# A change to a kernel

A Trainium2 kernel in Tile for eight cores. Each change is traced through the code before it is run; then its result is given, and at the end why.

## The inputs

From the reference program:

~~~python
D_MODEL = 1024
BATCH = 1
SEQ = 512
DEPTH = 1
N_HEADS = 8
N_KV = 2
GQ = N_HEADS // N_KV
HD = 64
Q_WIDTH = N_HEADS * HD
KV_WIDTH = N_KV * HD
WINDOW = 128
BLK = 128
N_FGROUPS = 4
FG_DIM = 128
F_WIDTH = N_FGROUPS * FG_DIM
N_BUCKETS = 32
MAX_DIST = 128
D_FF = 2816
EPS = 1e-6
NEG = -1e30
IN_WIDTH = Q_WIDTH + 2 * KV_WIDTH + F_WIDTH + 2 * D_MODEL
kernel_name = "hybrid_window_gqa_fnet_gated_macaron"
_drawn_inputs = setup_float32
def setup_float32(seed: int = 0) -> dict:
    key = jax.random.key(0)
    ks = jax.random.split(key, 20)
    f32 = jnp.float32
    def w(k, shape, fan_in):
        return jax.random.normal(k, shape, f32) * (fan_in ** -0.5)
    def gain(k, shape):
        return 1.0 + 0.02 * jax.random.normal(k, shape, f32)
    return {
        "x": jax.random.normal(ks[0], (BATCH, SEQ, D_MODEL), f32),
        "g_ffn1": gain(ks[1], (DEPTH, D_MODEL)),
        "w_up1": w(ks[2], (DEPTH, D_MODEL, 2 * D_FF), D_MODEL),
        "w_down1": w(ks[3], (DEPTH, D_FF, D_MODEL), D_FF),
        "g_mix": gain(ks[4], (DEPTH, D_MODEL)),
        "w_in": w(ks[5], (DEPTH, D_MODEL, IN_WIDTH), D_MODEL),
        "b_gate": 0.01 * jax.random.normal(ks[6], (DEPTH, 2 * D_MODEL), f32),
        "sink": 0.5 * jax.random.normal(ks[7], (DEPTH, N_HEADS), f32),
        "rel_bias": 0.5 * jax.random.normal(ks[8], (N_BUCKETS, N_HEADS), f32),
        "w_branch_a": w(ks[9], (DEPTH, Q_WIDTH, D_MODEL), Q_WIDTH),
        "w_branch_b": w(ks[10], (DEPTH, F_WIDTH, D_MODEL), F_WIDTH),
        "w_out": w(ks[11], (DEPTH, D_MODEL, D_MODEL), D_MODEL),
        "g_ffn2": gain(ks[12], (DEPTH, D_MODEL)),
        "w_up2": w(ks[13], (DEPTH, D_MODEL, 2 * D_FF), D_MODEL),
        "w_down2": w(ks[14], (DEPTH, D_FF, D_MODEL), D_FF),
        "g_final": gain(ks[15], (D_MODEL,)),
    }
def setup_float32(seed=0):
    import zlib
    import numpy as np
    out = dict(_drawn_inputs(seed))
    spreads = {}
    factors = {'g_ffn1': 6.11,
     'g_mix': 7.208,
     'b_gate': 64.0,
     'sink': 8.0,
     'g_ffn2': 7.717,
     'g_final': 8.168}
    for name, (base, spread) in spreads.items():
        noise = np.random.default_rng([zlib.crc32(name.encode()), seed]).standard_normal(out[name].shape)
        drawn = base * np.exp(spread * noise) if base else spread * noise
        out[name] = __import__('jax').numpy.asarray(drawn.astype(out[name].dtype))
    for name, factor in factors.items():
        out[name] = (out[name] * factor).astype(out[name].dtype)
    return out
def setup_inputs():
    return {k: jnp.asarray(v).astype(jnp.bfloat16) for k, v in setup_float32(0).items()}
~~~

## The kernel

This version passes the check below.

~~~python
import numpy as np
import ml_dtypes
import concourse.bass as bass
import concourse.tile as tile
from concourse import mybir
BF = mybir.dt.bfloat16
F32 = mybir.dt.float32
F16 = mybir.dt.float16
I32 = mybir.dt.int32
MAGIC = float(0x5F204000)
RS_R1, RS_B, RS_C0, RS_C3 = 2.0172807434242364, -1.3375883791519332, 1.765450589203098, -0.6877953664671215
ACT = mybir.ActivationFunctionType
ALU = mybir.AluOpType
AX = mybir.AxisListType
ENG = mybir.EngineType
ALL = ("core_a", "core_b", "hbm")
EPS = 1e-6
HID = 352
UPW = 2 * HID
ACTN = {(0, 1), (-1, 0), (-1, 1), (-1, 2), (-1, 3), (0, 2), (0, 3), (1, 0), (1, 1), (1, 2), (1, 3), (2, 1), (2, 2)}
def input_shard_spec():
    return {
        "w_down1": (None, ALL, None),
        "w_down2": (None, ALL, None),
        "w_branch_a": (None, None, ALL),
        "w_branch_b": (None, None, ALL),
        "w_out": (None, ALL, None),
    }
def _constants():
    p = np.arange(128)
    ident = np.eye(128)
    ones = np.full((128, 128), 1.0 / 1024)
    sel = (p[:, None] % 16 == np.arange(16)[None, :]).astype(np.float64)
    ang = 2 * np.pi * np.outer(p, p) / 128
    one = np.ones((128, 64))
    epsr = np.zeros((128, 128))
    epsr[0] = np.float32(EPS).astype(ml_dtypes.bfloat16).astype(np.float64)
    epsr[1] = EPS - epsr[0]
    cst = np.concatenate([ident, ones, 0.5 * sel, epsr, one, np.cos(ang), np.sin(ang), ident[::-1]], axis=1)
    s = np.arange(512)
    k1 = np.arange(257)
    k2 = np.arange(1, 256)
    a1 = 2 * np.pi * (np.outer(s, k1) % 512) / 512
    a2 = 2 * np.pi * (np.outer(s, k2) % 512) / 512
    dft = np.concatenate([np.cos(a1), np.sin(a2)], axis=1) / 256.0
    dft = dft.reshape(4, 128, 512).transpose(1, 0, 2).reshape(128, 2048)
    rel = np.arange(512) - 255
    n = np.abs(rel)
    half, max_exact = 16, 8
    n_safe = np.maximum(n, 1).astype(np.float32)
    large = max_exact + (np.log(n_safe / max_exact) / np.log(128 / max_exact) * (half - max_exact)).astype(np.int32)
    large = np.minimum(large, half - 1)
    bucket = (rel > 0).astype(np.int32) * half + np.where(n < max_exact, n, large)
    onehot = np.zeros((33, 512))
    for i in range(512):
        if n[i] <= 128:
            onehot[bucket[i], i] = 1.0
        else:
            onehot[32, i] = -1e30
    bf = lambda a: np.ascontiguousarray(a.astype(np.float32)).astype(ml_dtypes.bfloat16)
    return bf(cst), bf(dft), bf(onehot)
def kernel(tc, ins, outs):
    nc = tc.nc
    out = outs[0]
    cst_np, dft_np, oh_np = _constants()
    cst_d = nc.inline_tensor(cst_np, name="cst_tab")
    dft_d = nc.inline_tensor(dft_np, name="dft_tab")
    oh_d = nc.inline_tensor(oh_np, name="oh_tab")
    sync, act, dve, pe, pool = nc.sync, nc.scalar, nc.vector, nc.tensor, nc.gpsimd
    pid = sync.partition_id()
    from contextlib import ExitStack
    with ExitStack() as es:
        sb = es.enter_context(tc.sbuf_pool(name="sb", bufs=1))
        wk = es.enter_context(tc.sbuf_pool(name="wk", bufs=2))
        dr = es.enter_context(tc.tile_pool(name="dr", bufs=1, space=bass.MemoryType.DRAM))
        psA = es.enter_context(tc.psum_pool(name="psA", bufs=4))
        psD = es.enter_context(tc.psum_pool(name="psD", bufs=2))
        psS = es.enter_context(tc.psum_pool(name="psS", bufs=2))
        def mm_tile():
            return psA.tile([128, 512], F32, name="mm")
        def dn_tile():
            return psD.tile([128, 512], F32, name="dn")
        def sm_tile():
            return psS.tile([128, 512], F32, name="sm")
        xloc = sb.tile([64, 1024], BF, name="xloc")
        cst = sb.tile([128, 464], BF, name="cst")
        trg = sb.tile([128, 384], BF, name="trg")
        ident, ones = cst[:, 0:128], cst[:, 128:256]
        sel50, epsr, one = cst[:, 256:272], cst[0:2, 272:400], cst[0:2, 400:464]
        cosd, sind = trg[:, 0:128], trg[:, 128:256]
        g1b = sb.tile([8, 128], BF, name="g1b")
        gb = sb.tile([24, 128], BF, name="gb")
        gbg = sb.tile([2, 128], BF, name="gbg")
        wu = [sb.tile([128, 8 * UPW + 32], BF, name=f"wu{l}") for l in range(2)]
        wd = [sb.tile([128, 3, 1024], BF, name=f"wd{l}") for l in range(2)]
        wqk = sb.tile([128, 8, 128], BF, name="wqk")
        wvf = sb.tile([128, 8, 128], BF, name="wvf")
        wg = sb.tile([128, 2, 8, 128], BF, name="wg")
        wba = sb.tile([64, 8, 128], BF, name="wba")
        wbb = sb.tile([128, 4, 128], BF, name="wbb")
        wo = sb.tile([128, 1024], BF, name="wo")
        dft = sb.tile([128, 4, 512], BF, name="dft")
        oh = sb.tile([33, 512], BF, name="oh")
        rb = sb.tile([33, 1], BF, name="rb")
        skb = sb.tile([1, 1], BF, name="skb")
        scr = dr.tile([1, 512], BF, name="scr")
        bias = sb.tile([128, 384], BF, name="bias")
        brev = sb.tile([128, 384], BF, name="brev")
        w_in = ins["w_in"][0]
        def UPIECE(l, k, i, gated=False):
            v = wu[l][:, 0 : 8 * UPW].rearrange("p (c k f) -> p c k f", c=8, k=2)
            src = ins["w_up1" if l == 0 else "w_up2"][0].rearrange("(c p) (k f) -> p c k f", p=128, k=2)
            sl = slice(4 * i, 4 * i + 4)
            if gated:
                gate(v[0:1, 4 * i, k, 0:1])
            sync.dma_start(out=v[:, sl, k], in_=src[:, sl, k, bass.ds(pid * HID, HID)])
        def load_down(l, w):
            sync.dma_start(out=wd[l][:, 0:2, :], in_=w[0, 0:256].rearrange("(c p) f -> p c f", p=128))
            sync.dma_start(out=wd[l][0:96, 2, :], in_=w[0, 256:352])
        def load_in(dst, start, n):
            sync.dma_start(out=dst, in_=w_in[:, bass.ds(start, n)].rearrange("(c p) f -> p c f", p=128))
        def gate(t):
            dve.memset(t, 0.0)
        act.dma_start(out=cst[:], in_=cst_d[:, 0:464])
        act.dma_start(out=g1b[:], in_=ins["g_ffn1"][0].rearrange("(c p) -> c p", p=128))
        xr = ins["x"][0].rearrange("(j r) d -> j r d", j=4)
        sync.dma_start(out=xloc[:], in_=xr[:, bass.ds(pid * 16, 16), :])
        UPIECE(0, 0, 0)
        UPIECE(0, 0, 1)
        UPIECE(0, 1, 0)
        def SMALL():
            for i, g in enumerate(("g_mix", "g_ffn2", "g_final")):
                src = ins[g][0] if len(ins[g].shape) == 2 else ins[g][:]
                sync.dma_start(out=gb[8 * i : 8 * i + 8, :], in_=src.rearrange("(c p) -> c p", p=128))
            bg = ins["b_gate"][0].rearrange("(k r p) -> k r p", k=2, p=128)
            sync.dma_start(out=gbg[:], in_=bg[:, bass.ds(pid, 1), :].rearrange("k r p -> (k r) p"))
            sync.dma_start(out=rb[0:32, :], in_=ins["rel_bias"][:, bass.ds(pid, 1)])
            sync.dma_start(out=skb[:], in_=ins["sink"][:, bass.ds(pid, 1)])
            sync.dma_start(out=oh[:], in_=oh_d[:, :])
        def LOADS1():
            gate(wd[0][0:1, 0, 0:1])
            load_down(0, ins["w_down1"])
            sync.dma_start(out=trg[:], in_=cst_d[:, 464:848])
            sync.dma_start(out=wbb[:], in_=ins["w_branch_b"][0].rearrange("(c p) f -> p c f", p=128))
            SMALL()
            load_in(wqk[:, :, 0:64], pid * 64, 64)
            load_in(wqk[:, :, 64:128], (pid // 4) * 64 + 512, 64)
            load_in(wvf[:, :, 0:64], (pid // 4) * 64 + 640, 64)
            load_in(wvf[:, :, 64:128], pid * 64 + 768, 64)
            for h in range(2):
                sync.dma_start(out=dft[:, 2 * h : 2 * h + 2].rearrange("p c k -> p (c k)"), in_=dft_d[:, 1024 * h : 1024 * h + 1024])
        def GPIECE(k, h):
            gate(wg[0:1, k, 4 * h, 0:1])
            start = pid * 128 + (1280 + 1024 * k)
            src = w_in[:, bass.ds(start, 128)].rearrange("(c p) f -> p c f", p=128)
            sync.dma_start(out=wg[:, k, 4 * h : 4 * h + 4], in_=src[:, 4 * h : 4 * h + 4])
        def APIECE():
            gate(wba[0:1, 0, 0:1])
            sync.dma_start(out=wba[:], in_=ins["w_branch_a"][0].rearrange("(c p) f -> p c f", p=64))
        def OPIECE():
            gate(wo[0:1, 0:1])
            sync.dma_start(out=wo[:], in_=ins["w_out"][0])
        def WPIECE(h):
            w = ins["w_down2"]
            gate(wd[1][0:1, h, 0:1])
            n = 96 if h == 2 else 128
            sync.dma_start(out=wd[1][0:n, h, :], in_=w[0, h * 128 : h * 128 + n])
        hsrc = [[sb.tile([128, 128], F16, name=f"hs{s}{j}") for j in range(4)] for s in range(3)]
        hall = [[sb.tile([128, 8, 8, 16], F16, name=f"ha{s}{j}") for j in range(4)] for s in range(3)]
        rc = [[sb.tile([128, 1024], BF, name=f"rc{s}{j}") for j in range(4)] for s in range(3)]
        rt = sb.tile([128, 512], BF, name="rt")
        rtall = sb.tile([128, 8, 512], BF, name="rtall")
        ot = [sb.tile([64, 128], BF, name=f"ot{n}") for n in range(4)]
        otall = [sb.tile([64, 8, 128], BF, name=f"oa{n}") for n in range(4)]
        yall = [sb.tile([128, 1024], BF, name=f"yall{j}") for j in range(4)]
        shared = [t[:] for s in range(3) for t in hall[s] + rc[s]] + [rtall[:]] + [t[:] for t in otall] + [t[:] for t in yall]
        cc = es.enter_context(tc.collective(replica_groups=[list(range(8))], shared_outs=shared, sems=40))
        semi = iter(cc.sems)
        def gather(dst, src, pat, dst_ap=None):
            s = next(semi)
            dst_ap = dst[:] if dst_ap is None else dst_ap
            n = cc.remote_dma_broadcast_einops(dst_ap, src, remote_sem=s, repeat=pat)
            cc.wait_inc(s, n, acquire=[dst_ap])
        def gatherh(dst, src):
            gather(dst, src[:], "R p f -> S p R f", dst_ap=dst[:].rearrange("p r c q -> p r (c q)"))
        def scatter(dst, src):
            s = next(semi)
            n = cc.remote_dma_broadcast_einops(dst[:], src[:], remote_sem=s, rearrange="R (S q) f -> S (R q) f")
            cc.wait_inc(s, n, acquire=[dst[:]])
        es.enter_context(tc.manual_schedule(engines={ENG.PE, ENG.Activation, ENG.DVE, ENG.Pool, ENG.SP}))
        gT = sb.tile([128, 34], F32, name="gT")
        xT = sb.tile([128, 8, 64], F32, name="xT")
        dve.memset(wu[0][:, 8 * UPW :], 0.0)
        dve.memset(wu[1][:, 8 * UPW :], 0.0)
        dve.memset(rb[32:33, :], 1.0)
        warm = sb.tile([128, 512], BF, name="warm")
        dve.memset(warm[:], 0.0)
        zr = sb.tile([128, 32], BF, name="zr")
        zx = sb.tile([64, 32], BF, name="zx")
        ssel = sb.tile([128, 4, 32], F32, name="ssel")
        gfin = sb.tile([128, 256], BF, name="gfin")
        yTs = [sb.tile([128, 8, 32], BF, name=f"yT{j}") for j in range(3)]
        for zt in [zr[:], zx[32:64, :], ssel[:], gfin[:]] + [t[:] for t in yTs]:
            dve.memset(zt, 0.0)
        dum = sb.tile([1, 2], F32, name="dum")
        dve.memset(dum[:], 1.0)
        def rsq(m, n, nm):
            r = wk.tile([128, n], F32, name=nm)
            act.activation(r[:], m, ACT.Abs_reciprocal_sqrt, scale=RS_C3 * RS_C3)
            return r
        def RSQLOAD():
            act.activation(dum[:, 1:2], dum[:, 0:1], ACT.Abs_reciprocal_sqrt)
        def SILULOAD():
            act.activation(dum[:, 1:2], dum[:, 0:1], ACT.Silu)
        def EXPLOAD():
            act.activation(dum[:, 1:2], dum[:, 0:1], ACT.Exp)
        def rsqrt(m, n, nm):
            y = wk.tile([128, n], F32, name=nm + "y")
            t = wk.tile([128, n], F32, name=nm + "t")
            q = wk.tile([128, n], F32, name=nm + "q")
            dve.tensor_scalar(y[:].bitcast(I32), m.bitcast(I32), -0.5, MAGIC, op0=ALU.mult, op1=ALU.add)
            dve.tensor_tensor(t[:], y[:], y[:], op=ALU.mult)
            dve.tensor_tensor(t[:], t[:], m, op=ALU.mult)
            dve.scalar_tensor_tensor(q[:], t[:], RS_B, t[:], op0=ALU.add, op1=ALU.mult)
            dve.scalar_tensor_tensor(y[:], t[:], RS_R1, y[:], op0=ALU.subtract, op1=ALU.mult)
            dve.scalar_tensor_tensor(y[:], q[:], RS_C0, y[:], op0=ALU.add, op1=ALU.mult)
            return y
        def warmup(n, w=512):
            junk = sm_tile()
            for _ in range(n):
                pe.matmul(junk[:, 0:w], lhsT=warm[:, 0:128], rhs=warm[:, 0:w], start=True, stop=True)
        RSQLOAD()
        warmup(6)
        t = sm_tile()
        pe.matmul(t[:, 0:8], lhsT=g1b[:], rhs=ident[0:8, 0:8], start=True, stop=True)
        act.activation(gT[:, 0:8], t[:, 0:8], ACT.Copy, scale=RS_C3)
        x0 = sm_tile()
        for c in range(8):
            pe.matmul(x0[:, c * 16 : c * 16 + 16], lhsT=xloc[0:16, c * 128 : c * 128 + 128], rhs=ident[0:16, 0:16], start=True, stop=True)
        x0v = x0[:, 0:128].rearrange("p (c t) -> p c t", c=8)
        sq00 = sb.tile([128, 8, 16], BF, name="sq00")
        act.activation(sq00[:], x0v, ACT.Square)
        xp = mm_tile()
        for c in range(8):
            pe.matmul(xp[:, c * 64 : c * 64 + 64], lhsT=xloc[:, c * 128 : c * 128 + 128], rhs=ident[0:64, 0:64], start=True, stop=True)
        xpv = xp[:].rearrange("p (c t) -> p c t", c=8)
        ss0 = sm_tile()
        pe.matmul(ss0[:, 0:16], lhsT=epsr, rhs=one[:, 0:16], start=True, stop=False)
        for c in range(8):
            pe.matmul(ss0[:, 0:16], lhsT=ones, rhs=sq00[:, c, :], start=False, stop=(c == 7))
        rs0 = rsq(ss0[:, 0:16], 16, "rn")
        sq0 = sb.tile([128, 8, 64], BF, name="sq0")
        act.activation(sq0[:], xpv, ACT.Square)
        g8 = gT[:, 0:8].unsqueeze(2)
        gx00 = sb.tile([128, 8, 16], F32, name="gx00")
        dve.tensor_tensor(gx00[:], x0v, g8.to_broadcast([128, 8, 16]), op=ALU.mult)
        def hmul(dst, gx, rsb, s, j):
            if (s, j) in ACTN:
                dve.scalar_tensor_tensor(dst, gx, -1.0, rsb, op0=ALU.mult, op1=ALU.mult)
            else:
                dve.tensor_tensor(dst, gx, rsb, op=ALU.mult)
        def hput(j, gx, rs):
            hmul(hsrc[0][j][:].rearrange("p (c q) -> p c q", c=8), gx, rs.unsqueeze(1).to_broadcast([128, 8, 16]), -1, j)
            gatherh(hall[0][j], hsrc[0][j])
        hput(0, gx00[:], rs0[:])
        UPIECE(0, 1, 1, gated=True)
        ssp = sm_tile()
        pe.matmul(ssp[:, 0:64], lhsT=epsr, rhs=one, start=True, stop=False)
        for c in range(8):
            pe.matmul(ssp[:, 0:64], lhsT=ones, rhs=sq0[:, c, :], start=False, stop=(c == 7))
        rsr = rsq(ssp[:, 0:64], 64, "r0")
        act.activation(xT[:], xpv, ACT.Copy)
        SILULOAD()
        gx0 = sb.tile([128, 8, 64], F32, name="gx0")
        dve.tensor_tensor(gx0[:], xpv, g8.to_broadcast([128, 8, 64]), op=ALU.mult)
        warmup(4)
        for j in range(1, 4):
            hput(j, gx0[:, :, 16 * j : 16 * j + 16], rsr[:, 16 * j : 16 * j + 16])
        LOADS1()
        xres = [[xT[:, :, 16 * j : 16 * j + 16] for j in range(4)]]
        for s in range(3):
            xres.append([sb.tile([128, 8, 16], F32, name=f"xr{s}{j}")[:] for j in range(4)])
        hid = {}
        gu = {}
        def upmm(l, j, base):
            ha = hall[0 if l == 0 else 2][j]
            t = mm_tile()
            for h in range(3):
                for c in range(8):
                    o = c * UPW + base + h * 128
                    pe.matmul(t[:, h * 128 : h * 128 + 128], lhsT=wu[l][:, o : o + 128], rhs=ha[:, :, c, :], start=(c == 0), stop=(c == 7))
            return t
        def UPA(l, j):
            g = upmm(l, j, 0)
            a = wk.tile([128, 384], F32, name="ag")
            act.activation(a[:], g[:, 0:384], ACT.Silu)
            gu[l, j] = a
        def UPB(l, j):
            a = gu[l, j]
            u = upmm(l, j, HID)
            hd = wk.tile([128, 3, 128], BF, name="hd")
            dve.tensor_tensor(hd[:].rearrange("p h t -> p (h t)"), a[:], u[:, 0:384], op=ALU.mult)
            hid[l, j] = hd
        def evac_rs(s, j, tiles):
            pd = wk.tile([128, 1024], BF, name="pd")
            if s == 1 and j == 9:
                act.activation(pd[:, 0:512], tiles[0][:], ACT.Copy)
            else:
                dve.tensor_copy(pd[:, 0:512], tiles[0][:])
            act.activation(pd[:, 512:1024], tiles[1][:], ACT.Copy)
            scatter(rc[s][j], pd)
        def DOWN(l, j):
            hd = hid[l, j]
            tiles = []
            for half in range(2):
                t = dn_tile()
                for h in range(3):
                    k = 96 if h == 2 else 128
                    pe.matmul(t[:], lhsT=hd[0:k, h, :], rhs=wd[l][0:k, h, half * 512 : half * 512 + 512], start=(h == 0), stop=(h == 2))
                tiles.append(t)
            evac_rs(0 if l == 0 else 2, j, tiles)
        st = {}
        def SUM(s, j):
            t = sm_tile()
            for c in range(8):
                pe.matmul(t[:, c * 16 : c * 16 + 16], lhsT=rc[s][j][:, c * 128 : c * 128 + 128], rhs=sel50, start=True, stop=True)
            x1 = xres[s + 1][j]
            dve.tensor_tensor(x1, t[:, 0:128].rearrange("p (c q) -> p c q", c=8), xres[s][j], op=ALU.add)
            sq = wk.tile([128, 128], BF, name="sq")
            act.activation(sq[:].rearrange("p (c q) -> p c q", c=8), x1, ACT.Square)
            gx = wk.tile([128, 8, 16], F32, name="gx")
            gcol = gT[:, 8 * (s + 1) : 8 * (s + 1) + 8]
            dve.tensor_tensor(gx[:], x1, gcol.unsqueeze(2).to_broadcast([128, 8, 16]), op=ALU.mult)
            st[s, j] = (sq, gx)
        def NORMA(s, j):
            sq, gx = st[s, j]
            t = sm_tile()
            pe.matmul(t[:, 0:16], lhsT=epsr, rhs=one[:, 0:16], start=True, stop=False)
            for c in range(8):
                pe.matmul(t[:, 0:16], lhsT=ones, rhs=sq[:, c * 16 : c * 16 + 16], start=False, stop=(c == 7))
            st["r", s, j] = (rsq if (s, j) in ACTN else rsqrt)(t[:, 0:16], 16, "rn")
        def NORMB(s, j):
            rs, gx = st["r", s, j], st[s, j][1]
            rsb = rs[:].unsqueeze(1).to_broadcast([128, 8, 16])
            if s < 2:
                hmul(hsrc[s + 1][j][:].rearrange("p (c q) -> p c q", c=8), gx[:], rsb, s, j)
                gatherh(hall[s + 1][j], hsrc[s + 1][j])
            else:
                yT = yTs[j]
                hmul(yT[:, :, 0:16], gx[:], rsb, s, j)
                st["y", j] = yT
        def NORM(s, j):
            NORMA(s, j)
            NORMB(s, j)
        def TOKTAB():
            dve.tensor_copy(zr[:, 0:16], sel50)
            dve.tensor_copy(zx[32:64, 0:16], ident[32:64, 48:64])
            gf = ins["g_final"][:]
            for g in range(4):
                dve.tensor_scalar(ssel[:, g, 0:16], sel50, 1.0 / 512, None, op0=ALU.mult)
                sync.dma_start(out=gfin[32 * g : 32 * g + 16, :], in_=bass.AP(gf.tensor, gf.offset + 256 * g, [[0, 16], [1, 256]]))
        def DOWNL(l=1):
            hd = hid[l, 3]
            pd = wk.tile([128, 1024], BF, name="pd")
            for a, n, t in ((0, 512, dn_tile()), (512, 256, dn_tile()), (768, 256, mm_tile())):
                for h in range(3):
                    k = 96 if h == 2 else 128
                    pe.matmul(t[:, 0:n], lhsT=hd[0:k, h, :], rhs=wd[l][0:k, h, a : a + n], start=(h == 0), stop=(h == 2))
                if a == 512:
                    act.activation(pd[:, a : a + n], t[:, 0:n], ACT.Copy)
                else:
                    dve.tensor_copy(pd[:, a : a + n], t[:, 0:n])
                if a != 512:
                    sl = slice(0, 512) if a == 0 else slice(512, 1024)
                    scatter(rc[2 * l][3][:, sl], pd[:, sl])
        def TOK(k):
            if k == 0:
                at["tok"] = mm_tile()
            t = at["tok"]
            src, z, r = (xloc, zx, slice(32, 64)) if k == 0 else (rc[k - 1][3], zr, slice(0, 128))
            for g in range(4):
                pe.matmul(t[32 * g : 32 * g + 32, 0:256], lhsT=z[r], rhs=src[r, 256 * g : 256 * g + 256], start=(k == 0), stop=(k == 3))
        def put(j, y):
            sm, n = next(semi), 0
            for g in range(4):
                n += cc.remote_dma_broadcast_einops(yall[j][:, 256 * g : 256 * g + 256], y[32 * g : 32 * g + 16, :], remote_sem=sm, repeat="R q f -> S (R q) f")
            cc.wait_inc(sm, n, acquire=[yall[j][:]])
            sync.dma_start(out=out[0, 128 * j : 128 * j + 128, :], in_=yall[j][:])
        def TOKN():
            t = at["tok"][:, 0:256]
            jk = sb.tile([128, 256], BF, name="tokj")
            ssq = sb.tile([128, 1], F32, name="tokss")
            act.activation(jk[:], t, ACT.Square, accum_out=ssq[:])
            m = sm_tile()
            pe.matmul(m[:, 0:1], lhsT=epsr, rhs=one[:, 0:1], start=True, stop=False)
            pe.matmul(m[:, 0:1], lhsT=ssel[:].rearrange("p g q -> p (g q)"), rhs=ssq[:], start=False, stop=True)
            ri = sb.tile([128, 1], F32, name="tokri")
            act.activation(ri[:], m[:, 0:1], ACT.Abs_reciprocal_sqrt)
            y = sb.tile([128, 256], BF, name="toky")
            dve.scalar_tensor_tensor(y[:], t, ri[:], gfin[:], op0=ALU.mult, op1=ALU.mult)
            put(3, y)
        def FIN(j):
            yT = st["y", j]
            yq = wk.tile([128, 256], BF, name="yq")
            t = dn_tile()
            for i in range(2):
                for g in range(4):
                    pe.matmul(t[32 * g : 32 * g + 32, 128 * i : 128 * i + 128], lhsT=yT[:, 2 * g + i, :], rhs=ident, start=True, stop=True)
            dve.tensor_copy(yq[:], t[:, 0:256])
            put(j, yq)
        qT = sb.tile([64, 512], F16, name="qT")
        kT = sb.tile([64, 512], F16, name="kT")
        vf = sb.tile([128, 4, 128], BF, name="vf")
        at = {}
        ga = sb.tile([128, 2, 512], F32, name="ga")
        def ev(e, dst, src, scale=1.0):
            if e == "a":
                act.activation(dst, src, ACT.Copy, scale=scale)
            elif scale == 1.0:
                dve.tensor_copy(dst, src)
            else:
                dve.tensor_scalar(dst, src, scale, None, op0=ALU.mult)
        def zmm(j, w):
            ha = hall[1][j]
            t = mm_tile()
            for c in range(8):
                pe.matmul(t[:, 0:128], lhsT=w[:, c, :], rhs=ha[:, :, c, :], start=(c == 0), stop=(c == 7))
            return t
        def ZQ(j, e="d"):
            t = zmm(j, wqk)
            sl = slice(128 * j, 128 * j + 128)
            ev(e, qT[:, sl], t[0:64, 0:128], 0.125)
            ev(e, kT[:, sl], t[64:128, 0:128])
        def ZF(j, e="a"):
            t = zmm(j, wvf)
            vt = wk.tile([128, 128], BF, name="vft")
            ev(e, vt[:], t[:, 0:128])
            at["vt", j] = vt
        def ZV(j, e="a"):
            t = mm_tile()
            pe.matmul(t[:, 0:128], lhsT=at["vt", j][:], rhs=ident, start=True, stop=True)
            ev(e, vf[:, j, :], t[:, 0:128])
        def ZG(j, k, raw=False):
            t = zmm(j, wg[:, k])
            dst = ga[:, k, 128 * j : 128 * j + 128]
            if raw:
                dve.tensor_copy(dst, t[:, 0:128])
            else:
                act.activation(dst, t[:, 0:128], ACT.Tanh, bias=gT[:, 32 + k : 33 + k], scale=0.5)
        def ZT(j, ks=(0, 1)):
            for k in ks:
                dst = ga[:, k, 128 * j : 128 * j + 128]
                act.activation(dst, dst, ACT.Tanh, bias=gT[:, 32 + k : 33 + k], scale=0.5)
        scs = [sb.tile([128, 385], F32, name=f"sc{n}") for n in range(4)]
        pps = [sb.tile([128, 385], BF, name=f"pp{n}") for n in range(4)]
        dgs = [sb.tile([128, 128], BF, name=f"dg{n}") for n in range(4)]
        pts = [sb.tile([128, 384], BF, name=f"pt{n}") for n in range(4)]
        dens = sb.tile([128, 4], F32, name="dens")
        def rng(n):
            lo, hi = max(n - 1, 0), min(n + 2, 4)
            return lo, hi, (hi - lo) * 128, (lo - (n - 1)) * 128
        def SCA(n):
            lo, hi, w, b0 = rng(n)
            t = mm_tile()
            pe.matmul(t[:, 0:w], lhsT=qT[:, n * 128 : n * 128 + 128], rhs=kT[:, lo * 128 : hi * 128], start=True, stop=True)
            sc = scs[n]
            mx = sb.tile([128, 1], F32, name=f"mx{n}")
            dve.tensor_tensor_reduce(sc[:, 1 : 1 + w], t[:, 0:w], bias[:, b0 : b0 + w], scale=1.0, scalar=sc[:, 0:1], op0=ALU.add, op1=ALU.max, accum_out=mx[:])
            nm = sb.tile([128, 1], F32, name=f"nm{n}")
            dve.tensor_scalar(nm[:], mx[:], -1.0, None, op0=ALU.mult)
            at["nm", n] = nm
        def SCB(n):
            lo, hi, w, b0 = rng(n)
            act.activation(pps[n][:, 0 : 1 + w], scs[n][:, 0 : 1 + w], ACT.Exp, bias=at["nm", n][:], accum_out=dens[:, n : n + 1])
        def SC2(n):
            rd = wk.tile([128, 1], F32, name="rd")
            dve.reciprocal(rd[:], dens[:, n : n + 1])
            dve.tensor_scalar(dgs[n][:], ident, rd[:], None, op0=ALU.mult)
        def PVT(n):
            lo, hi, w, b0 = rng(n)
            t = mm_tile()
            for i in range(hi - lo):
                pe.matmul(t[:, i * 128 : i * 128 + 128], lhsT=pps[n][:, 1 + i * 128 : 129 + i * 128], rhs=dgs[n][:], start=True, stop=True)
            act.activation(pts[n][:, 0:w], t[:, 0:w], ACT.Copy)
        def PVM(n):
            lo, hi, w, b0 = rng(n)
            t = mm_tile()
            for i in range(hi - lo):
                pe.matmul(t[0:64, 0:128], lhsT=vf[:, lo + i, 0:64], rhs=pts[n][:, i * 128 : i * 128 + 128], start=(i == 0), stop=(i == hi - lo - 1))
            dve.tensor_copy(ot[n][:], t[0:64, 0:128])
            gather(otall[n], ot[n][:], "R d t -> S d R t")
        def TABLES():
            t = sm_tile()
            pe.matmul(t[:, 0:2], lhsT=gbg[:], rhs=ident[0:2, 0:2], start=True, stop=True)
            act.activation(gT[:, 32:34], t[:, 0:2], ACT.Copy, scale=0.5)
            t = sm_tile()
            pe.matmul(t[:, 0:24], lhsT=gb[0:24, :], rhs=ident[0:24, 0:24], start=True, stop=True)
            act.activation(gT[:, 8:32], t[:, 0:24], ACT.Copy, scale=RS_C3)
            t = mm_tile()
            pe.matmul(t[0:1, :], lhsT=rb[:], rhs=oh[:], start=True, stop=True)
            bt = sb.tile([1, 512], BF, name="bt")
            act.activation(bt[:], t[0:1, :], ACT.Copy)
            sync.dma_start(out=scr[:], in_=bt[:])
            flat = scr[:].rearrange("a b -> (a b)")
            toep = bass.AP(flat.tensor, flat.offset, [[1, 128], [1, 384]])
            sync.dma_start(out=brev[:], in_=toep)
            one1 = sb.tile([1, 128], BF, name="one1")
            dve.memset(one1[:], 1.0)
            t = sm_tile()
            pe.matmul(t[:, 0:1], lhsT=one1[:], rhs=skb[:], start=True, stop=True)
            for n in range(4):
                dve.tensor_copy(scs[n][:, 0:1], t[:, 0:1])
        def BIAS():
            t = mm_tile()
            pe.matmul(t[:, 0:384], lhsT=trg[:, 256:384], rhs=brev[:], start=True, stop=True)
            act.activation(bias[:], t[:, 0:384], ACT.Copy)
        wcs = sb.tile([128, 2, 8, 128], BF, name="wcs")
        def WFOLD():
            for k, m in ((0, cosd), (1, sind)):
                for h in range(2):
                    t = mm_tile()
                    for r in range(4):
                        pe.matmul(
                            t[64:128, r * 128 : r * 128 + 128],
                            lhsT=m[:, (r % 2) * 64 : (r % 2) * 64 + 64],
                            rhs=wbb[:, 2 * h + r // 2, :],
                            start=True,
                            stop=True,
                        )
                    dst = wcs[64:128, k, 4 * h : 4 * h + 4].rearrange("p g f -> p (g f)")
                    act.activation(dst, t[64:128, :], ACT.Copy)
        rd_ps = {}
        def RD(j):
            if j == 0:
                rd_ps[0], rd_ps[1] = dn_tile(), dn_tile()
            for h in range(2):
                t = rd_ps[h]
                pe.matmul(t[64:128, 0:256], lhsT=vf[:, j, 64:128], rhs=dft[:, j, 256 * h : 256 * h + 256], start=(j == 0), stop=(j == 3))
            if j == 3:
                act.activation(rt[64:128, 0:256], rd_ps[0][64:128, 0:256], ACT.Copy)
                dve.tensor_copy(rt[64:128, 256:512], rd_ps[1][64:128, 0:256])
                gather(rtall, rt[64:128, :], "R d t -> S d R t", dst_ap=rtall[64:128])
        yqn = sb.tile([128, 257], F32, name="yqn")
        dve.memset(yqn[:, 0:1], 0.0)
        dve.memset(yqn[:, 256:257], 0.0)
        def YB(h):
            n = 257 - 2 * h
            ty = mm_tile()
            for r in range(8):
                pe.matmul(ty[:, 0:n], lhsT=wcs[64:128, h, r, :], rhs=rtall[64:128, r, 257 * h : 257 * h + n], start=(r == 0), stop=(r == 7))
            if h == 0:
                at["yp"] = ty
            else:
                act.activation(yqn[:, 1:256], ty[:, 0:255], ACT.Copy)
        m2 = sb.tile([128, 512], BF, name="m2")
        m1 = sb.tile([128, 512], BF, name="m1")
        def YM(h):
            yb = wk.tile([128, 256], F32, name="yb")
            yp = at["yp"]
            if h == 0:
                dve.tensor_tensor(yb[:], yp[:, 0:256], yqn[:, 0:256], op=ALU.subtract)
            else:
                dve.tensor_tensor(yb[:], yp[:, 256:0:-1], yqn[:, 256:0:-1], op=ALU.add)
            sl = slice(256 * h, 256 * h + 256)
            dve.scalar_tensor_tensor(m2[:, sl], ga[:, 1, sl], 1.0, yb[:], op0=ALU.add, op1=ALU.mult)
        def BA(j):
            t = dn_tile()
            for q in range(8):
                pe.matmul(t[:, 0:128], lhsT=wba[:, q, :], rhs=otall[j][:, q, :], start=(q == 0), stop=(q == 7))
            sl = slice(128 * j, 128 * j + 128)
            dve.scalar_tensor_tensor(m1[:, sl], ga[:, 0, sl], 1.0, t[:, 0:128], op0=ALU.add, op1=ALU.mult)
        def WO1(j):
            sl = slice(128 * j, 128 * j + 128)
            at["wo", j] = (mm_tile(), mm_tile())
            for half in range(2):
                pe.matmul(at["wo", j][half][:], lhsT=m1[:, sl], rhs=wo[:, half * 512 : half * 512 + 512], start=True, stop=False)
        def WO2(j):
            sl = slice(128 * j, 128 * j + 128)
            for half in range(2):
                pe.matmul(at["wo", j][half][:], lhsT=m2[:, sl], rhs=wo[:, half * 512 : half * 512 + 512], start=False, stop=True)
            evac_rs(1, j, at["wo", j])
        def W(n=1):
            warmup(n)
        UPA(0, 0)
        UPB(0, 0)
        UPA(0, 1)
        UPB(0, 1)
        DOWN(0, 0)
        UPA(0, 2)
        WFOLD()
        TABLES()
        GPIECE(0, 0)
        GPIECE(0, 1)
        UPIECE(1, 0, 0, True)
        UPB(0, 2)
        SUM(0, 0)
        DOWN(0, 1)
        NORM(0, 0)
        GPIECE(1, 0)
        UPA(0, 3)
        GPIECE(1, 1)
        UPIECE(1, 0, 1, True)
        UPB(0, 3)
        RSQLOAD()
        SUM(0, 1)
        DOWN(0, 2)
        NORM(0, 1)
        DOWNL(0)
        ZQ(0)
        SUM(0, 2)
        ZF(0)
        NORMA(0, 2)
        ZG(0, 0, True)
        NORMB(0, 2)
        SUM(0, 3)
        ZQ(1)
        NORMA(0, 3)
        EXPLOAD()
        NORMB(0, 3)
        ZF(1)
        APIECE()
        OPIECE()
        UPIECE(1, 1, 0, True)
        ZG(0, 1, True)
        ZV(0)
        ZQ(2)
        BIAS()
        ZV(1)
        SCA(0)
        SCB(0)
        ZF(2)
        SCA(1)
        SCB(1)
        ZQ(3)
        SC2(0)
        ZF(3)
        ZV(2)
        SCA(2)
        SCB(2)
        RD(0)
        RD(1)
        RD(2)
        SCA(3)
        ZV(3)
        SCB(3)
        SC2(1)
        PVT(0)
        RD(3)
        PVM(0)
        PVT(1)
        SC2(2)
        ZG(1, 0)
        PVM(1)
        PVT(2)
        SC2(3)
        ZG(1, 1)
        PVM(2)
        PVT(3)
        ZT(0)
        ZG(2, 0)
        PVM(3)
        ZG(2, 1)
        ZG(3, 0)
        ZG(3, 1)
        YB(1)
        RSQLOAD()
        BA(0)
        BA(1)
        WO1(0)
        YB(0)
        YM(0)
        UPIECE(1, 1, 1, True)
        WO2(0)
        BA(2)
        YM(1)
        WO1(1)
        WO2(1)
        BA(3)
        WPIECE(0)
        WO1(2)
        WO2(2)
        SUM(1, 0)
        WPIECE(1)
        WO1(3)
        WO2(3)
        NORM(1, 0)
        WPIECE(2)
        W()
        SUM(1, 1)
        NORM(1, 1)
        W(2)
        SUM(1, 2)
        NORM(1, 2)
        W()
        UPA(1, 0)
        SUM(1, 3)
        NORM(1, 3)
        SILULOAD()
        UPB(1, 0)
        UPA(1, 1)
        UPB(1, 1)
        TOKTAB()
        DOWN(1, 0)
        UPA(1, 2)
        UPB(1, 2)
        SUM(2, 0)
        DOWN(1, 1)
        NORM(2, 0)
        UPA(1, 3)
        RSQLOAD()
        FIN(0)
        SUM(2, 1)
        UPB(1, 3)
        NORMA(2, 1)
        DOWN(1, 2)
        NORMB(2, 1)
        DOWNL()
        FIN(1)
        TOK(0)
        SUM(2, 2)
        TOK(1)
        NORMA(2, 2)
        TOK(2)
        NORMB(2, 2)
        TOK(3)
        FIN(2)
        TOKN()
~~~

## The check

Each version is built for the chip and then run in the instruction-level simulator with its race detector on. The run must end, and the outputs must be finite and agree with the reference within bounds. A version can fail by a data race, a semaphore race, a deadlock, NaN or inf, wrong values, a read of memory that it has not written, or a refusal by the build. The simulator fills memory that was never written with NaN and refuses most reads of bytes that still belong to an earlier tile. Tile gives a tile its slot at its first write; tiles of one tag take their slots in the order in which the code first writes them, while other ready work may be reordered; a deadlock over slots is found when the kernel is built.

## Change 1, to the kernel above

~~~diff
--- before.py
+++ after.py
@@ -492,10 +492,10 @@
         def TABLES():
             t = sm_tile()
             pe.matmul(t[:, 0:2], lhsT=gbg[:], rhs=ident[0:2, 0:2], start=True, stop=True)
-            act.activation(gT[:, 32:34], t[:, 0:2], ACT.Copy, scale=0.5)
+            dve.tensor_scalar(gT[:, 32:34], t[:, 0:2], 0.5, None, op0=ALU.mult)
             t = sm_tile()
             pe.matmul(t[:, 0:24], lhsT=gb[0:24, :], rhs=ident[0:24, 0:24], start=True, stop=True)
-            act.activation(gT[:, 8:32], t[:, 0:24], ACT.Copy, scale=RS_C3)
+            dve.tensor_scalar(gT[:, 8:32], t[:, 0:24], RS_C3, None, op0=ALU.mult)
             t = mm_tile()
             pe.matmul(t[0:1, :], lhsT=rb[:], rhs=oh[:], start=True, stop=True)
             bt = sb.tile([1, 512], BF, name="bt")
@@ -601,6 +601,7 @@
         GPIECE(1, 1)
         UPIECE(1, 0, 1, True)
         UPB(0, 3)
+        BIAS()
         RSQLOAD()
         SUM(0, 1)
         DOWN(0, 2)
@@ -610,70 +611,69 @@
         SUM(0, 2)
         ZF(0)
         NORMA(0, 2)
-        ZG(0, 0, True)
         NORMB(0, 2)
         SUM(0, 3)
         ZQ(1)
         NORMA(0, 3)
         EXPLOAD()
         NORMB(0, 3)
-        ZF(1)
         APIECE()
         OPIECE()
-        UPIECE(1, 1, 0, True)
-        ZG(0, 1, True)
+        ZF(1)
+        ZG(0, 0, True)
         ZV(0)
         ZQ(2)
-        BIAS()
+        SCA(0)
+        ZF(2)
+        SCB(0)
+        SCA(1)
         ZV(1)
-        SCA(0)
-        SCB(0)
-        ZF(2)
-        SCA(1)
         SCB(1)
         ZQ(3)
+        ZF(3)
+        SCA(2)
         SC2(0)
-        ZF(3)
+        SCB(2)
         ZV(2)
-        SCA(2)
-        SCB(2)
+        SCA(3)
+        UPIECE(1, 1, 0, True)
         RD(0)
         RD(1)
-        RD(2)
-        SCA(3)
         ZV(3)
         SCB(3)
+        RD(2)
         SC2(1)
+        ZG(0, 1)
+        RD(3)
         PVT(0)
-        RD(3)
+        ZG(1, 0)
+        SC2(2)
         PVM(0)
         PVT(1)
-        SC2(2)
-        ZG(1, 0)
+        ZG(1, 1)
         PVM(1)
+        SC2(3)
         PVT(2)
-        SC2(3)
-        ZG(1, 1)
+        ZG(2, 0)
         PVM(2)
         PVT(3)
-        ZT(0)
-        ZG(2, 0)
+        ZG(2, 1)
         PVM(3)
-        ZG(2, 1)
+        ZT(0, (0, ))
         ZG(3, 0)
+        YB(1)
         ZG(3, 1)
-        YB(1)
         RSQLOAD()
         BA(0)
         BA(1)
-        WO1(0)
         YB(0)
         YM(0)
+        WO1(0)
+        WO1(1)
+        WO2(0)
         UPIECE(1, 1, 1, True)
-        WO2(0)
+        YM(1)
         BA(2)
-        YM(1)
-        WO1(1)
         WO2(1)
         BA(3)
         WPIECE(0)
@@ -685,13 +685,13 @@
         WO2(3)
         NORM(1, 0)
         WPIECE(2)
-        W()
+        W(2)
         SUM(1, 1)
         NORM(1, 1)
-        W(2)
+        W(3)
         SUM(1, 2)
         NORM(1, 2)
-        W()
+        W(2)
         UPA(1, 0)
         SUM(1, 3)
         NORM(1, 3)
~~~

### Trace

1. Hunks in order.
   - TABLES: `gT[:, 32:34]` and `gT[:, 8:32]` are now filled by `dve.tensor_scalar` from the `sm` PSUM tile, not by ACT.
   - BIAS() moves up to just after UPB(0, 3): one `mm` tile, reads `trg` and `brev`, writes `bias`.
   - The attention block is reordered: ZF/ZG/ZV/SCA/SCB/SC2/RD/PVT/PVM. This touches `mm`, `dn`, `vft` (2 slots), `vf`, `ga`, `dens`, `dgs`.
   - ZG(0, 1) loses raw mode, and ZT(0) becomes ZT(0, (0,)).
   - YB(1) moves before ZG(3, 1).
   - The output block becomes YB(0), YM(0), WO1(0), WO1(1), WO2(0), YM(1), BA(2), WO2(1): tag `mm` with 4 slots.
   - Warm-up counts change to 2, 3, 2: `sm` tiles.

2. TABLES. Is the new DVE operand legal? Input is fp32 PSUM, output is fp32 SBUF, and the constants are immediates. The Trainium skill's PSUM page lets VectorE read PSUM at any element-aligned address and allows one tensor input from there; there is only one. The scale factors 0.5 and RS_C3 are unchanged. Closed.

3. BIAS early. Are `brev` and `trg` written first? TABLES runs before GPIECE(0, 0) and contains `sync.dma_start(out=brev[:], in_=toep)`; LOADS1 loads `trg`. Both writes are earlier in the code and tracked on named tiles. The PE may stall for the DMA, but `scr` waits only on `bt`. The `mm` tile is freed by the ACT copy to `bias`. Closed.

4. `vft` has two slots. First writes run ZF(0), ZF(1), ZF(2), ZF(3). ZF(2) needs the tile of ZF(0), last read by ZV(0), now before ZF(2). ZF(3) needs the tile of ZF(1), last read by ZV(1), before ZF(3). ZV(2) and ZV(3) follow. Closed.

5. Scores. SCA(0) reads kT blocks 0..1, from ZQ(0) and ZQ(1). SCA(1) reads blocks 0..2, and ZQ(2) precedes it. SCA(2) and SCA(3) follow ZQ(3). Each SCB(n) follows its SCA(n), and each SC2(n) follows SCB(n). PVT(0) follows SC2(0), and PVT(1..3) follow SC2(1..3). PVM(0) reads vf 0..1, and PVM(2) reads vf 1..3; all ZV calls are earlier. Closed.

6. RD. `rd_ps` holds both `dn` slots from RD(0) to RD(3). Does a `dn_tile()` user fall between? Only ZV, SCB, SC2 and ZG lie there, using `mm` or SBUF. BA(0) comes later. RD(2) follows ZV(2), and RD(3) follows ZV(3). Closed.

7. Gates. ZG(0, 0) stays raw and ZT(0, (0,)) applies tanh to k=0. ZG(0, 1) applies tanh directly, so k=1 is transformed once. All `ga` writes precede YM and BA. Closed.

8. Output block, `mm` with 4 slots. YB(0) puts `at["yp"] = ty` in one slot. It is read by YM(0) and YM(1), so it is released only after YM(1). WO1(0) writes two more tiles, W0a and W0b (3 live). WO1(1) writes W1a (4 live) and then W1b, the fifth. Can any slot be free for W1b?
   - W0a and W0b: `start=True, stop=False`; released after the evacuation in WO2(0).
   - W1a: released after WO2(1).
   - `yp`: released after YM(1).
   
   Tiles of YB(1) and ZG(3, 1) are gone, but they belong to the same four slots.

9. Does one of those releases come without W1b? PE order is WO1(1) half 0, WO1(1) half 1 (writes W1b), WO2(0). So W0a and W0b need WO2(0), which stands behind W1b on PE. For `yp`, DVE order is YM(0), then `dve.tensor_copy(pd[:, 0:512], tiles[0][:])` from WO2(0)'s `evac_rs(1, 0, ...)`, then the UPIECE gate, then YM(1). That copy waits for WO2(0)'s matmul. The cycle is W1b waits for YM(1), YM(1) stands behind the copy, the copy waits for WO2(0), and WO2(0) stands behind W1b.

10. Could YM(1) be taken ahead of the copy? Its inputs (`yp`, `yqn`, `ga`) are ready, so free reordering would break the cycle. However, `tc.manual_schedule(engines={ENG.PE, ENG.Activation, ENG.DVE, ...})` names both PE and DVE, which points to code order on each. The old order had YM(1) before WO1(1), so its fifth tile could take `yp`'s slot.

11. Remaining places: UPIECE gates write one element of a region not yet read; W(n) uses one `sm` tile per call. Both are harmless.

12. Weighing: the only fault found is the slot cycle of step 9, certain if DVE and PE keep code order. It should appear when the kernel is built, before any value is computed. Forecast: a deadlock over the `mm` slots at WO1(1).

Verdict before the run: it deadlocks (chance of passing: 8 in 100).

### Result

The version deadlocked.

~~~text
concourse.bass_interp.DeadlockException: Deadlock detected!
Tile mm_1151 (needed by I-1153, InstMatmult from kernel.py::576) is waiting for a slot of tag 'mm' (without tag= or offset=, a tile's tag is its name) of pool 'psA' (bufs=4); all of that tag's slots are held by mm_1134, mm_1146, mm_1147, mm_1150.
If the tiles on a line above must be live at the same time, raise bufs= for their tag or give some of them another tag.
Core 0, ins I-1154, InstMatmult from kernel.py::580 deadlocked waiting for instruction I-1153, InstMatmult from kernel.py::576 to start in instruction I-1154
Core 0, ins I-1155, InstMatmult from kernel.py::580 deadlocked waiting for instruction I-1154, InstMatmult from kernel.py::580 to start in instruction I-1155
Core 0, ins I-1157, InstTensorCopy from kernel.py::309 deadlocked waiting for instruction I-1154, InstMatmult from kernel.py::580 to complete in instruction I-1157
Core 0, ins I-1158, InstActivation from kernel.py::310 deadlocked waiting for instruction I-1155, InstMatmult from kernel.py::580 to complete in instruction I-1158
Core 0, ins I-1159, InstRemoteDMABroadcastHostgenTriggerAnt from kernel.py::188 deadlocked waiting for instruction I-1157, InstTensorCopy from kernel.py::309 to complete in instruction I-1159
Core 0, ins I-1159, InstRemoteDMABroadcastHostgenTriggerAnt from kernel.py::188 deadlocked waiting for instruction I-1158, InstActivation from kernel.py::310 to complete in instruction I-1159
Core 0, ins I-1160, InstRemoteWaitInc from kernel.py::189 deadlocked waiting for instruction I-1159, InstRemoteDMABroadcastHostgenTriggerAnt from kernel.py::188 to complete in instruction I-1160
Core 0, ins I-1161, InstMemset from kernel.py::123 deadlocked waiting for instruction I-1157, InstTensorCopy from kernel.py::309 to start in instruction I-1161
Core 0, ins I-1162, InstDMACopy from kernel.py::116 deadlocked waiting for instruction I-1161, InstMemset from kernel.py::123 to complete in instruction I-1162
[cut]
~~~

## Trying a fix

Steps 8 and 9 found it: mm_1151 is WO1(1)'s second tile; mm_1134 is `yp`, mm_1146 and mm_1147 are WO1(0)'s tiles, mm_1150 is WO1(1)'s first. YM(1) stands behind copy I-1157, likely past the cut. It must precede WO1(1).

~~~diff
--- before.py
+++ after.py
@@ -670,8 +670,8 @@
         YM(0)
         WO1(0)
+        YM(1)
         WO1(1)
         WO2(0)
         UPIECE(1, 1, 1, True)
-        YM(1)
         BA(2)
         WO2(1)
~~~

YM(1) needs only `yp`, `yqn` and `ga`, all written earlier, so it frees the `yp` slot before WO1(1)'s second tile wants it. The peak stays at four `mm` slots, and WO1(2) takes those that WO2(0)'s evacuation frees. The two `yb` slots fit both halves. No new buffer is added. The remaining risk is a fault in the kernel that the deadlock hid; the calls from WO2(1) on keep their order apart from warm-up counts. Chance of passing: 91 in 100.

The patched version passed the check.

The run confirms that the `mm` cycle is gone and that no later fault was hidden; it was not run on a chip. "It must precede WO1(1)" is too strong: moving WO2(0) ahead of WO1(1) would also free slots. "Likely past the cut" guesses at left-out lines. The patch cures the fault, keeps WO1(1) ahead of WO2(0), and gives up only the change's place for YM(1) behind WO2(0)'s copy.

## Why change 1 failed

A tag has `bufs` slots, and under `manual_schedule` the named engines keep code order. A first write that finds no free slot therefore needs a holder whose last use, read or write, does not stand behind that write, whether on the same engine or through a wait on another. The rule comes from the code and the message.

In the kernel before the change, WO2(0) and YM(1) both preceded WO1(1), so the three earlier tiles could be released first.

On a chip. The build stops while the instructions are being ordered, so no program exists and nothing reaches a chip.

The trace in hindsight. The forecast of a deadlock was right. Steps 8 and 9 decided it, and both hold. Step 10 rested on reading `manual_schedule` as code order on PE and DVE; the message settles that, with waits for an earlier instruction of the same engine to start. The trace named no second fault, and the patched version passes with the other hunks kept.

To carry over. When calls are moved in a kernel whose engines keep code order, count the tiles of each tag live at each new first write against `bufs`, and where no slot is free, check that some holder's last use, read or write, does not stand behind that write through the engine queues.
